# A change to a kernel

A Trainium2 kernel in raw Bass. Each change is traced through the code before it is run; then its result is given, and at the end why.

## The inputs

From the reference program:

~~~python
D_MODEL = 1024
BATCH = 1
SEQ = 512
DEPTH = 2
HEAD_DIM = 64
BLOCK = 128
DIFF_HEADS = 6
DIFF_QK_DIM = HEAD_DIM // 2
DIFF_V_DIM = HEAD_DIM
DIFF_WIDTH = DIFF_HEADS * DIFF_V_DIM
GMLP_GROUPS = 4
GMLP_GROUP_DIM = 64
GMLP_WIDTH = GMLP_GROUPS * GMLP_GROUP_DIM
CHUNK = 128
SWA_HEADS = 6
SWA_KV_HEADS = 2
SWA_GROUP = SWA_HEADS // SWA_KV_HEADS
SWA_WIDTH = SWA_HEADS * HEAD_DIM
WINDOW = 128
MIX_WIDTH = DIFF_WIDTH + GMLP_WIDTH + SWA_WIDTH
IN_SIZES = (DIFF_HEADS * 2 * DIFF_QK_DIM, DIFF_HEADS * 2 * DIFF_QK_DIM, DIFF_WIDTH,
            GMLP_WIDTH, GMLP_WIDTH,
            SWA_WIDTH, SWA_KV_HEADS * HEAD_DIM, SWA_KV_HEADS * HEAD_DIM)
IN_WIDTH = 384 + 384 + 384 + 256 + 256 + 384 + 128 + 128
D_FF = ((-(-8 * D_MODEL // 3) + 255) // 256) * 256
PLE_DIM = 256
N_ATTN_HEADS = DIFF_HEADS + SWA_HEADS
ALIBI_MAX_EXP = 8.0
EPS = 1e-6
NEG_INF = -1e30
RET_HEADS = 4
RET_DK = 128
RET_DV = 128
RET_CHUNK = 128
RET_THETA = 10000.0
DIL_HEADS = 8
DIL_DH = 64
def setup_inputs(seed=0):
    out = dict(first_inputs(seed))
    for name, value in second_inputs(seed + 1).items():
        if name != "x":
            out[name + "_2"] = value
    return out
def setup_inputs(seed=0):
    import zlib
    import numpy as np
    out = dict(_drawn_inputs(seed))
    spreads = {}
    factors = {'lam_q2': 6.723,
     'gmlp_ln_b': 4.587,
     'swa_sinks': 5.18,
     'g_ple_gate': 3.877,
     'ffn_pre_norm_2': 4.539,
     'gla_b_a_2': 5.654,
     'ffn_post_norm_2': 4.741}
    for name, (base, spread) in spreads.items():
        noise = np.random.default_rng([zlib.crc32(name.encode()), seed]).standard_normal(out[name].shape)
        drawn = base * np.exp(spread * noise) if base else spread * noise
        out[name] = __import__('jax').numpy.asarray(drawn.astype(out[name].dtype))
    for name, factor in factors.items():
        out[name] = (out[name] * factor).astype(out[name].dtype)
    return out
~~~

## The kernel

This version passes the check below. Parts that the changes do not touch are left out, as marked.

~~~python
import math
from contextlib import ExitStack
import numpy as np
import concourse.bass as bass
from concourse import mybir
F32 = mybir.dt.float32
F32R = mybir.dt.float32r
I32 = mybir.dt.int32
ACT = mybir.ActivationFunctionType
ALU = mybir.AluOpType
AX = mybir.AxisListType
P = 128
D = 1024
S = 512
# ... lines 15 to 22 left out
PLAIN, PAIRS_ST = 10, 17
BLOCK = UNIT // 2
A11, A12, S1, S3, S2, S4, A22 = range(7)
B11, T1, T2, B21, B22, T3, T4 = range(7)
# ... lines 27 to 50 left out
def linears():
    out = []
    for l in range(LAYERS):
        out += [(f"a_in{l}", 18, 18, 16 if l else 8), (f"a_out{l}", 8, 0, 9), (f"a_ffn_in{l}", PLAIN, PLAIN + PAIRS_ST, 16),
                (f"a_ffn_out{l}", FT, 0, FT), (f"a_ple_up{l}", 2, 0, 0), (f"a_gate{l}", 8, 11, 8)]
    for l in range(LAYERS):
        n, cat = ((28, 8), (25, 8))[l]
        out += [(f"b_pre_in{l}", PLAIN, PLAIN + PAIRS_ST, 8 if l else 16), (f"b_pre_out{l}", FT, 0, FT),
                (f"b_mix_in{l}", n, n, 8), (f"b_mix_out{l}", 8, 0, cat),
                (f"b_post_in{l}", PLAIN, PLAIN + PAIRS_ST, 8), (f"b_post_out{l}", FT, 0, FT)]
# ... lines 61 to 66 left out
    for name, n, banks, moving in linears():
# ... lines 68 to 89 left out
def program(nc, x_in, p_in, weights, cols_in, gmlp_in, dist_in, ident_in, rotary_in,
# ... lines 91 to 93 left out
    with ExitStack() as ctx:
# ... lines 95 to 110 left out
        w_lo, w_sum = sb_shared("w_lo", [P, RING, UNIT], F32, F32R)
# ... lines 112 to 151 left out
        bank = ctx.enter_context(nc.psum_tensor("bank", [P, 8, 512], F32))
        banks = [bank[:, i, :] for i in range(8)]
# ... lines 154 to 207 left out
        st_sum, st_hi, st_lo = sem("st_sum"), sem("st_hi"), sem("st_lo")
        st_prod, st_copy, st_u = sem("st_prod"), sem("st_copy"), sem("st_u")
        form_sum, form_hi, form_lo = sem("form_sum"), sem("form_hi"), sem("form_lo")
        gate_begun = sem("gate_begun")
# ... lines 212 to 264 left out
        FIRST = [sum(a + b for a, b in WORK[:n]) for n in range(len(WORK) + 1)]
        UNIT_SLOT, UNIT_EARLY = {}, {}
        for s in range(9, 18):
            last = 8 * (s - 8) - 1
            UNIT_SLOT[s] = max(n for n in range(SLOTS) if FIRST[n] <= last and sum(WORK[n]))
# ... lines 270 to 308 left out
        PT_ACT = [sum(pt_by_act(q) for q in range(p + 1)) for p in range(PAIRS)]
# ... lines 310 to 330 left out
        B_FIRST = [sum(a + b for a, b in B_WORK[:n]) for n in range(len(B_WORK) + 1)]
# ... lines 332 to 380 left out
            SQUARES[n], SQ[n], USED[n], STEP[n], SUMS[n] = parts, n_sq, n_used, n_step, n_sums
            n_sq += len(parts)
            n_used += len(parts) - (2 if n in TWO_STEPS else 0)
            n_step += 2 if n in TWO_STEPS else 1
            n_sums += 2 if n in TWO_STEPS else n not in DIRECT
        def part(half):
            return slice(0, S) if half is None else HALF[half]
        def blocks(half):
            return range(TB) if half is None else range(2 * half, 2 * half + 2)
        def used(name, i):
            return USED[name] + i - (name in TWO_STEPS and i > KT - 1)
        def sq_at(name, i):
            k, half = SQUARES[name][i]
            return sq[:, k % 4, part(half)]
        def summed_by_pe(name, half):
            if (name, half) == ("final", 1):
                return 3
            return KT - DIRECT.get(name, KT)
        def turned(name, half):
            return (half is not None or name not in DIRECT) and (name, half) != ("final", 1)
        def last_square(name, half):
            return SQUARES[name].index((KT - 1, half))
        GATE_ITEMS = SQUARES["a_ple0"]
        def half_before(l, name):
            return 6 * l + (3 if name == "a_gate" else 0)
        XR, n_xr = {}, 0
        for n in [f"a_{k}{l}" for l in range(LAYERS) for k in ("mix", "ffn", "ple")] + [
                f"b_{k}{l}" for l in range(LAYERS) for k in ("pre", "mix", "post")]:
            XR[n] = n_xr
            n_xr += 16 if n[0] == "a" and n[2] in "mp" or n == "b_post1" else 8
        XIN = {"a_in1": "a_ple0", "b_pre_in0": "a_ple1", "b_pre_in1": "b_post0"}
        for l in range(LAYERS):
            XIN.update({f"a_ffn_in{l}": f"a_mix{l}", f"a_gate{l}": f"a_ffn{l}", f"b_mix_in{l}": f"b_pre{l}",
                        f"b_post_in{l}": f"b_mix{l}"})
        XIN = {k: XR[v] for k, v in XIN.items()}
        FFN = {n: FT * i for i, n in enumerate(("a_ffn_in0", "a_ffn_in1", "b_pre_in0", "b_post_in0", "b_pre_in1",
                                                "b_post_in1"))}
        def ffn_no(name):
            return FFN[name.replace("out", "in")] // FT
        class Pairs:
            def __init__(self, name):
                L, i = lin[name], ffn_no(name)
                self.u0, self.e0, self.i = L.u0, L.e0, i
                self.f0 = FFN[name] + PLAIN // 2
                self.g0 = L.e0 + PLAIN
                self.sum0, self.hi0, self.lo0 = 4 * PAIRS_ST * i, (7 * PAIRS_ST + 4) * i, (7 * PAIRS_ST + 4) * i
                self.prod0, self.copy0, self.u_0 = (7 * PAIRS_ST + 3) * i, 3 * PAIRS_ST * i, PAIRS_ST * i
                self.slot0 = L.u0 + PLAIN
                self.form0 = 7 * i
                self.loads0 = (16 * ((PAIRS_ST + 1) // 2) * i, 16 * (PAIRS_ST // 2) * i)
                m = 4 if name[0] == "a" else 0
                wide = lambda t: t.rearrange("p a (b c) -> p (a b) c", c=S // 2)
                late = [wide(mvl[:, m + j:m + j + 2, :]) for j in (0, 2)]
                self.both = {B21: mvh[:, m:m + 4, :]}
                split = lambda j: mvh[:, m:m + 4, :].rearrange("p k (j c) -> p j k c", j=2)[:, j]
                def homes(y, big, scr):
                    ys = [wide(y[:, 2 * j:2 * j + 2, :]) for j in range(1, 4)]
                    tail = [wide(big[:, FT + 2 * j:FT + 2 * j + 2, :]) for j in range(3)]
                    return {B11: ys[0], T3: ys[1], T1: ys[2], B21: tail[0], B22: tail[1], T2: tail[2],
                            T4: wide(scr[:, 6:8, :])}
                self.full, self.low = homes(y, big, scr), homes(y_r, big_r, scr_r)
                tabs = [tab_r[:, 1024 * j:1024 * (j + 1)].rearrange("p (a c) -> p a c", c=S // 2) for j in range(2)]
                pair = lambda t: t.rearrange("p (s a) (b c) -> p s (a b) c", s=2, c=S // 2)
                self.normal = [pair(y[:, 2:6, :]), pair(big[:, FT:FT + 4, :])]
                self.high = {B11: wide(scr_r[:, 8:10, :]), T1: tabs[0], T2: tabs[1]}
                self.high.update({B21: split(0), B22: late[0], T3: self.low[B21], T4: self.low[B22]})
                self.low.update({B21: split(1), B22: late[1]})
            def block(self, of, form, n=1):
                at = (2 * (self.slot0 % RING) + form) % 8
                return of[:, at // 2:(at + n + 1) // 2, :].rearrange("p a b -> p (a b)")[
                    :, at % 2 * BLOCK:at % 2 * BLOCK + n * BLOCK]
            def hi(self, form, n=1):
                return self.block(w_hi, form, n)
            def lo(self, form, n=1):
                return self.block(w_lo, form, n)
            def sum(self, form, n=1):
                return self.block(w_sum, form, n)
            def raw(self, p, row, half):
                return w_raw[:, (self.slot0 + 2 * (p % 2) + row) % RING, half * BLOCK:(half + 1) * BLOCK]
# ... lines 460 to 468 stand in the diff
                return self.side_bank(p)[:, 0:S // 2] if self.wide(p) else self.side_bank(p)[:, S // 2:S]
            def sides(self, p, part):
                at = 0 if p % 2 else 2
                return bank[:, at:at + 2, part * S // 2:(part + 1) * S // 2]
        def pair_loop(eng, first, last, body):
            with eng.Fori(0, (last - first) // 2) as t:
                for j in range(2):
                    body(t, first + j)
            if (last - first) % 2:
                body(0, last - 1)
        parted = scr[:, 2:4, :]
        fifth = scr[:, 5, :].rearrange("p (a c) -> p a c", c=S // 2)
        DOWN_BEFORE = {"b_mix_in0": "b_pre_out0", "b_mix_in1": "b_pre_out1", "b_pre_in1": "b_post_out0"}
        def hidden_slot(name):
            return 0 if name[0] == "a" else 4
        Z_AT = {(4, 1): (0, 1), (5, 0): (2, 3)}
        EXP_AT, LN_AT, LOG_AT = (5, 0), (6, 0), (6, 0)
        SUM_AT = {(7 + h, 0): h for h in range(GLA_H)}
        KEY_AT = {(8 + h, 1): h for h in range(GLA_H)}
        GV_AT = {(10 + i, 0): i for i in range(8)}
        KV_AT = {(12 + 2 * h, 1): (h, 0) for h in range(GLA_H)}
        KV_AT.update({(13 + 2 * h, 0): (h, 1) for h in range(GLA_H)})
        O_AT = {(13 + 2 * h, 1): (h, 0) for h in range(GLA_H)}
        O_AT.update({(14 + 2 * h, 0): (h, 1) for h in range(GLA_H)})
        STATS_AT = {(14 + 2 * h, 1): h for h in range(GLA_H)}
        NORM_AT = {(15 + 2 * h, 0): h for h in range(GLA_H)}
        TURN_AT = {(18, 1): 0, (20, 1): 1, (22, 1): 2, (24, 0): 3}
        GATED0 = 2 * LAYERS + RET_H
        block = ctx.enter_context(nc.Block())
        @block.sync
        def _(sp):
            def load(u, slot):
                return sp.dma_start(w_raw[:, slot, :], weights[bass.ds(u, 1), :, :].rearrange("u p n -> p (u n)"))
            sp.dma_start(cols[:, :], cols_in).then_inc(cols_loaded, 16)
            for u in range(RING):
                load(u, u).then_inc(w_loaded[u], 16)
                for k in ((0,), (1,), (2, 3), (4, 5, 6, 7))[u]:
                    sp.dma_start(x[:, k, :], x_in[:, k, :]).then_inc(x_loaded[k], 16)
            sp.dma_start(ident[:, :], ident_in).then_inc(consts, 16)
            def plain(c0, c1, w0, after=None):
                for c in range(c0, min(c0 + RING, c1)) if after else ():
                    p = PAIRS_ST - 1 - (PAIRS_ST - 1 - (c - c0) // 2) % 2
                    if (c - c0) % 2:
                        sp.wait_ge(st_lo, after.lo0 + 7 * (p + 1) + 2)
                    else:
                        sp.wait_ge(st_sum, after.sum0 + 4 * (p + 1))
                    load(w0 + c, c % RING).then_inc(w_loaded[c % RING], 16)
                c0 += RING if after else 0
                turns = (c1 - c0) // RING
                if turns:
                    with sp.Fori(0, turns) as t:
                        for j in range(RING):
                            sp.wait_ge(w_lo_ready, t * RING + c0 - RING + j + 1)
                            load(t * RING + w0 + c0 + j, (c0 + j) % RING).then_inc(w_loaded[(c0 + j) % RING], 16)
                for c in range(c0 + turns * RING, c1):
                    sp.wait_ge(w_lo_ready, c - RING + 1)
                    load(w0 + c, c % RING).then_inc(w_loaded[c % RING], 16)
            def pairs(name):
                L, st = lin[name], Pairs(name)
                def load_row(t, p, row):
                    slot = (st.slot0 + 2 * (p % 2) + row) % RING
                    load(t * 4 + L.w0 + PLAIN + 2 * p + row, slot).then_inc(st_loaded[p % 2][row], 16)
                for p in range(2):
                    sp.wait_ge(w_lo_ready, L.u0 + PLAIN - RING + 2 * p + 2)
                    load_row(0, p, 0)
                    load_row(0, p, 1)
                def body(t, p):
                    if p == 2:
                        sp.wait_ge(st_lo, st.lo0 + 5)
                    else:
                        sp.wait_ge(st_sum, t * 8 + st.sum0 + 4 * (p - 1))
                    load_row(t, p, 0)
                    sp.wait_ge(st_lo, t * 14 + st.lo0 + 7 * (p - 1) + {2: 4, 3: 3}.get(p, 2))
                    load_row(t, p, 1)
                body(0, 2)
                body(0, 3)
                pair_loop(sp, 4, PAIRS_ST, body)
            c0, after = RING, None
            for name in [n for n in lin if in_pairs(n)]:
# ... lines 548 to 753 left out
        def _(act):
# ... lines 755 to 873 left out
            def ffn_in(name):
# ... lines 875 to 879 left out
                def form_high(form):
                    order = (B11, T1, T2, T3, B22, B21, T4)
# ... lines 882 to 885 left out
                def high(form, src, more=1):
                    nc.scalar.activation(st.hi(form), src, ACT.Copy).then_inc(st_hi, more)
                def raw_high(t, p, form, row, half, more=1):
                    act.wait_ge(st_loaded[p % 2][row], t * 16 + st.loads0[p % 2] + 16 * (p // 2 + 1))
                    high(form, st.raw(p, row, half), more)
                def sum_high(t, q, form, more=1):
                    act.wait_ge(st_sum, t * 8 + st.sum0 + 4 * q + (S1, S2, S4, S3).index(form) + 1)
                    high(form, st.sum(form), more)
# ... lines 894 to 911 left out
                def period(t, p):
# ... lines 913 to 922 left out
                    if p == 1:
                        silu_pair(t, 0)
                        sum_high(t, 1, S4)
# ... lines 926 to 931 left out
                    if q < PAIRS_ST:
# ... lines 933 to 940 left out
                    if q < PAIRS_ST:
# ... lines 942 to 946 left out
                    if p != 1:
                        raw_high(t, p, A22, 1, 1, 1 if q < PAIRS_ST else 3)
                    if p:
                        sixth_copy(t, p)
                    if q < PAIRS_ST:
                        sum_high(t, q, S2)
                        product_done(t, p, 5)
                        raw_high(t, q, A12, 0, 1)
# ... lines 955 to 957 left out
                    if p:
                        silu_pair(t, p)
                        if q < PAIRS_ST:
                            sum_high(t, q, S4)
                    if q == PAIRS_ST - 1:
# ... lines 963 to 965 left out
                def first_high(form, n, more=1):
                    act.wait_ge(st_sum, st.sum0 + n)
                    high(form, st.sum(form), more)
                for s in range(PLAIN - RING):
# ... lines 970 to 974 left out
                    if s == 5:
                        form_high(T1)
                        form_high(T2)
# ... lines 978 to 984 left out
                first_high(S2, 3, 2)
                raw_high(0, 0, A12, 0, 1)
                first_high(S4, 4)
                act.wait_ge(unit_done, L.u0 + PLAIN)
                form_high(B21)
# ... lines 990 to 992 left out
                pair_loop(act, 2, PAIRS_ST - 2, period)
                period(0, PAIRS_ST - 2)
                period(0, PAIRS_ST - 1)
            def down_high(in_name, i):
                c, st = lin[in_name].u0 + PLAIN + i, Pairs(in_name)
                act.wait_ge(st_prod, st.prod0 + 7 * (PAIRS_ST - 1) + (5, 7, 7, 10)[i])
# ... lines 999 to 1311 left out
        def _(dve):
# ... lines 1313 to 1382 left out
            def enter_halves(name, gain, norm, update, beside):
                L = lin[name]
                low_weights(L.u0 + 1)
                def low(k, half):
                    at = part(half)
                    dve.wait_ge(mv_hi, L.m0 + KT * half + k + 1)
                    nc.vector.scalar_tensor_tensor(out=mvl[:, k, at], in0=x[:, k, at], scalar=col(gain, k),
                                                   in1=mvh[:, k, at].bitcast(F32), op0=ALU.mult,
                                                   op1=ALU.subtract).then_inc(mv_lo, 1)
                for half in range(2):
                    spread_ready(norm, half)
                    for k in range(KT + 1):
# ... lines 1395 to 1398 left out
                        if k:
                            low(k - 1, half)
# ... lines 1401 to 1418 left out
            def enter_mixed(l):
                L, gain, mixed = lin[f"b_post_in{l}"], f"b_post{l}", add_mix(l)
                def low(k):
                    dve.wait_ge(mv_hi, L.m0 + k + 1)
                    nc.vector.scalar_tensor_tensor(out=mvl[:, k, :], in0=x[:, k, :], scalar=col(gain, k),
                                                   in1=mvh[:, k, :].bitcast(F32), op0=ALU.mult,
                                                   op1=ALU.subtract).then_inc(mv_lo, 1)
                for k in range(KT - 1):
                    mixed(k)
                low(0)
                low(1)
                mixed(KT - 1)
                for k in range(2, KT):
                    low(k)
            def ffn_in(name):
# ... lines 1434 to 1448 left out
                        scalar=col(name[:-1].replace("a_ffn_in", "a_pre_ffn").replace("_in", "") + name[-1], k),
                        in1=banks[BCAST][:, :].rearrange("p (a c) -> p a c", c=S // 2), op0=ALU.mult, op1=ALU.mult)
                    if k == 3:
                        last.then_inc(form_sum, 1)
                    if k == KT - 1:
                        last.then_inc(dve_chain, 1)
                        chain.n += 1
                def form_low(form):
                    order = (B11, T1, T2, B21, B22, T3, T4)
                    dve.wait_ge(form_hi, st.form0 + order.index(form) + 1)
                    nc.vector.tensor_tensor(st.low[form], st.full[form], st.high[form].bitcast(F32),
                                            ALU.subtract).then_inc(form_lo, 1)
                def low(form, src, more, n=1):
                    nc.vector.tensor_tensor(st.lo(form, n), src, st.hi(form, n).bitcast(F32),
                                            ALU.subtract).then_inc(st_lo, more)
                def high_ready(t, q, n):
                    dve.wait_ge(st_hi, t * 14 + st.hi0 + 7 * q + n)
                def summed(t, q, form, a, b):
                    nc.vector.tensor_tensor(st.sum(form), a, b, ALU.add).then_inc(st_sum, 1)
                def sum_ready(t, q, n):
                    dve.wait_ge(st_sum, t * 8 + st.sum0 + 4 * q + n)
                def product_done(t, p, n):
                    dve.wait_ge(st_prod, t * 14 + st.prod0 + 7 * p + n)
                def first_sum(t, q):
                    dve.wait_ge(st_loaded[q % 2][1], t * 16 + st.loads0[q % 2] + 16 * (q // 2 + 1))
                    summed(t, q, S1, st.raw(q, 1, 0), st.raw(q, 1, 1))
                def second_sum(t, q):
                    sum_ready(t, q, 1)
                    summed(t, q, S2, st.sum(S1), st.raw(q, 0, 0))
                def fourth_sum(t, q):
                    sum_ready(t, q, 2)
                    summed(t, q, S4, st.sum(S2), st.raw(q, 0, 1))
                def third_sum(t, q):
                    summed(t, q, S3, st.raw(q, 0, 0), st.raw(q, 1, 0))
                def hidden(t, p):
                    product_done(t, p + 1, 3)
                    dve.wait_ge(silu_done, t * 2 + st.f0 + p + 1)
                    dve.wait_ge(st_u, t * 2 + st.u_0 + p + 1)
                    dst = big[:, bass.ds(t * 2 + PLAIN // 2 + p, 1), :].rearrange("p a b -> p (a b)")
                    nc.vector.scalar_tensor_tensor(out=dst, in0=st.chain_bank(p)[:, :], scalar=-1.0,
                                                   in1=g1[:, p % 2, :], op0=ALU.mult,
                                                   op1=ALU.mult).then_inc(hidden_ready, 1)
                def down_low(i):
                    dve.wait_ge(mv_hi, lin[name.replace("in", "out")].m0 + i + 1)
                    at = hidden_slot(name) + i
                    nc.vector.tensor_tensor(mvl[:, at, :], big[:, i, :], mvh[:, at, :].bitcast(F32),
                                            ALU.subtract).then_inc(mv_lo, 1)
                def last_half(t, p):
                    product_done(t, p, 7)
                    chained = st.chain_bank(p)
                    nc.vector.tensor_tensor(chained[:, S // 2:S], chained[:, 0:S // 2], fifth[:, p % 2, :],
                                            ALU.add).then_inc(st_u, 1)
                def period(t, p):
                    q = p + 1
                    more = q < PAIRS_ST
                    if p == 1:
                        high_ready(t, q, 1)
                        low(S3, st.sum(S3), 1)
                    if more:
                        high_ready(t, q, 2)
                        low(A11, st.raw(q, 0, 0), 1)
                        product_done(t, p, 2)
                        first_sum(t, q)
                    else:
                        down_low(0)
                        down_low(1)
                    if p:
                        hidden(t, p - 1)
                        high_ready(t, q, 3 if p == 1 else 4)
                        low(A22, st.raw(p, 1, 1), 1 if more else 2)
                    if more:
                        product_done(t, p, 4)
                        second_sum(t, q)
                        sum_ready(t, q, 2)
                        if p > 1:
                            low(S1, st.sum(S1, 2), 2, 2)
                        elif p:
                            high_ready(t, q, 4)
                            low(S1, st.sum(S1), 1)
# ... lines 1528 to 1543 stand in the diff
                        halves = lambda a: a.rearrange("p (j c) -> p j c", j=2)
# ... lines 1545 to 1564 stand in the diff
                    for k in range(KT):
                        normal(k)
                        if k == 1:
                            unit(4)
                    full = st.full
                    dve.wait_ge(dve_chain, chain.n)
                    nc.vector.tensor_tensor(full[T1], full[B11], full[T3], ALU.subtract).then_inc(form_sum, 1)
                    unit(5)
                    dve.wait_ge(form_sum, st.form0 + 2)
                    nc.vector.scalar_tensor_tensor(out=full[T2], in0=full[T1], scalar=-1.0, in1=full[B22], op0=ALU.mult,
                                                   op1=ALU.subtract).then_inc(form_sum, 1)
                    nc.vector.tensor_tensor(full[T3], full[B22], full[T3], ALU.subtract).then_inc(form_sum, 3)
                    dve.wait_ge(form_sum, st.form0 + 3)
                    nc.vector.scalar_tensor_tensor(out=full[T4], in0=full[T2], scalar=-1.0, in1=full[B21], op0=ALU.mult,
                                                   op1=ALU.subtract).then_inc(form_sum, 1)
                    unit(6)
                    form_low(B11)
                    form_low(T1)
                    unit(7)
                    high_ready(0, 0, 2)
                    low(A11, st.raw(0, 0, 0), 2)
                    first_sum(0, 0)
                    third_sum(0, 0)
                    form_low(T2)
                    dve.wait_ge(unit_done, L.u0 + PLAIN - 1)
                    second_sum(0, 0)
                    dve.wait_ge(st_sum, st.sum0 + 3)
                    summed(0, 0, S4, st.sum(S2), st.raw(0, 0, 1))
                    high_ready(0, 0, 4)
                    low(S1, st.sum(S1, 2), 2, 2)
                    unit(8)
                    high_ready(0, 0, 7)
                    low(A12, st.raw(0, 0, 1), 1)
                    high_ready(0, 0, 8)
                    low(S2, st.sum(S2, 2), 2, 2)
                    unit(9)
                    for form in (B21, B22, T3, T4):
                        form_low(form)
                    period(0, 0)
                    period(0, 1)
                    pair_loop(dve, 2, PAIRS_ST - 2, period)
                    period(0, PAIRS_ST - 2)
                    period(0, PAIRS_ST - 1)
                    hidden(0, PAIRS_ST - 1)
                tail()
            def ffn_out(name):
                L, slot0 = lin[name], hidden_slot(name)
                def body(t, s):
                    dve.wait_ge(mv_hi, t * RING + L.m0 + s + 1)
                    src = big[:, bass.ds(t * RING + s, 1), :].rearrange("p a b -> p (a b)")
                    nc.vector.tensor_tensor(mvl[:, slot0 + s % 4, :], src, mvh[:, slot0 + s % 4, :].bitcast(F32),
                                            ALU.subtract).then_inc(mv_lo, 1)
                if name[0] == "a":
                    dve.wait_ge(p_hi, int(name[-1]) + 1)
                    nc.vector.tensor_tensor(mvl[:, 4:6, :], y[:, 0:2, :], mvh[:, 4:6, :].bitcast(F32),
                                            ALU.subtract).then_inc(p_lo, 1)
                for f in range(4, 6):
                    body(0, f)
                with dve.Fori(0, (FT - 6) // RING) as t:
                    for j in range(RING):
                        body(t, 6 + j)
            def window_low(l, b):
                dve.wait_ge(mv_hi, moved(l, f"w{b}") + 1)
                nc.vector.tensor_tensor(window_cat(mvl, b), banks[OUT][:, 0:3 * P].rearrange("p (a b) -> p a b", b=P),
                                        window_cat(mvh, b).bitcast(F32), ALU.subtract).then_inc(mv_lo, 1)
            def mixer_unit(s):
                L, m = lin["b_mix_in0"], B_TILES[s]
                src, i = banks[LIN[s % 4 if s < B_DENSE else s % 2]], s - 4
                dve.wait_ge(unit_done, L.u0 + s + 1)
                if not 0 <= i < 16:
                    nc.vector.tensor_tensor(big[:, m, :], src[:, :], rstd_b[:, :], ALU.mult).then_inc(bank_free, 1)
                    return
                cos, sin, step = (2, 3, 32) if i < 8 else (0, 1, 64)
                dve.wait_ge(tables_scaled, 2 if i < 8 else 4)
                ge(dve, rotated, i - 1)
                for p0 in range(0, P, 2 * step):
                    for a, b in ((p0, p0 + step), (p0 + step, p0)):
                        nc.vector.tensor_tensor(swapped[b:b + step, i % 2, :], src[a:a + step, :],
                                                y[a:a + step, sin, :], ALU.mult)
                nc.vector.tensor_tensor(big[:, m, :], src[:, :], y[:, cos, :], ALU.mult).then_inc(bank_free, 1)
# ... lines 1645 to 2120 left out
        def _(pe):
# ... lines 2122 to 2138 left out
            def wide(name):
                L = lin[name]
                mixed = name.startswith("b_mix_out")
                def body(t, s):
                    slot = (L.u0 + s) % RING
                    pe.wait_ge(w_lo_ready, t * RING + L.u0 + s + 1)
                    bank = mix_bank(int(name[-1]), s) if mixed else banks[LIN[s % 4]]
                    if not mixed:
                        pe.wait_ge(bank_free, t * RING + L.e0 + s - 3)
                    for k in range(8):
                        last = three(bank, slot, k, k, k == 0, k == 7)
                    last.then_inc(unit_done, 1)
                return L, body
# ... lines 2152 to 2188 left out
            def halves(norm, product):
                for half in range(2):
                    for i in range(SPLIT_FROM, KT):
                        for k in range(KT):
                            last = product(i, k, half)
# ... lines 2194 to 2200 left out
            def from_x(name, beside=None, units=None, after=None):
                L, body = wide(name)
# ... lines 2203 to 2270 left out
                        if j == 0:
                            pe.wait_ge(mv_lo, m0 + k + 1)
                        of_x(j, k)
                    if j == 0:
                        sum_squares(name)
                    if j == 2:
                        spread(name)
                done = RING
                if name in SPLIT_PRE:
                    done = RING + 1
                    pe.wait_ge(w_hi_ready, L.u0 + done)
                    pe.wait_ge(bank_free, L.e0 + done - 4)
                    low_last(banks[LIN[RING % 4]], L.u0 + RING, range(KT), True).then_inc(unit_done, 1)
                if in_pairs(name):
                    rest(L, body, done, 1)
                    s = L.n - 1
                    pe.wait_ge(w_lo_ready, L.u0 + s + 1)
                    pe.wait_ge(bank_free, L.e0 + s - 3)
                    for i in range(KT):
                        k = (hidden_slot(name) + i) % KT
                        last = three(banks[LIN[s % 4]], (L.u0 + s) % RING, k, k, i == 0, i == KT - 1)
                        if i == 3:
                            last.then_inc(mv_free, 1)
                    last.then_inc(unit_done, 1)
                    paired_units(name)
                    return
                if beside is None and units is None:
                    rest(L, body, RING)
                    return
                for s in range(RING, units or L.n):
                    if s >= done:
                        body(0, s)
                    if beside is not None:
                        beside(s)
            def paired_units(name):
                L, st = lin[name], Pairs(name)
                def product(t, p, bank, weight, n_hi, n_lo, form, begin, more=1):
                    if p == 0:
                        order = (B11, T1, T2, B21, B22, T3, T4)
                        pe.wait_ge(form_hi, st.form0 + order.index(form) + 1)
                        pe.wait_ge(form_lo, st.form0 + order.index(form) + 1)
                    pe.wait_ge(st_hi, t * 14 + st.hi0 + 7 * p + n_hi)
                    high, low = st.high[form], st.low[form]
                    both = st.both[form] if form in st.both and st.wide(p) else None
                    if both is not None:
                        whole = bank
                    for k in range(4):
                        w = st.hi(weight)[:, k * P:(k + 1) * P]
                        if both is not None:
                            nc.tensor.matmul(whole, w, both[:, k, :], start=(begin and k == 0), stop=False, skip_group_check=True)
                            continue
                        nc.tensor.matmul(bank, w, high[:, k, :], start=(begin and k == 0), stop=False,
                                         skip_group_check=True)
                        nc.tensor.matmul(bank, w, low[:, k, :], start=False, stop=False, skip_group_check=True)
                    pe.wait_ge(st_lo, t * 14 + st.lo0 + 7 * p + n_lo)
                    bank = bank[:, 0:S // 2] if both is not None else bank
                    for k in range(4):
                        w = st.lo(weight)[:, k * P:(k + 1) * P]
                        last = nc.tensor.matmul(bank, w, high[:, k, :], start=False, stop=(k == 3),
                                                skip_group_check=True)
                    last.then_inc(st_prod, more)
                def fourth(t, p, more=1):
                    pe.wait_ge(st_u, t * 2 + st.u_0 + p + 1)
                    product(t, p + 1 if p else 0, st.chain_bank(p)[:, 0:S // 2], A22, 4 if p else 11, (2 if p == PAIRS_ST - 1 else 3) if p else 11, T4,
                            False, more)
                def copied(t, p, n):
                    pe.wait_ge(st_copy, t * 6 + st.copy0 + 3 * p + n)
                def period(t, p):
                    chained, left, right = st.chain_bank(p)[:, 0:S // 2], st.side_bank(p)[:, 0:S // 2], st.right(p)
                    fifth_at, third_at = right, right
                    if st.wide(p):
                        left = st.left_bank(p)[:, :]
                    if p == 1:
                        pe.wait_ge(bank_free, st.g0)
                    elif p:
                        pe.wait_ge(hidden_ready, t * 2 + st.f0 + p - 1)
                        pe.wait_ge(bank_free, t * 2 + st.g0 + p - 1)
                    product(t, p, chained, A11, 2, 1 if p < 2 else 2, B11, True)
                    product(t, p, fifth_at, S1, 3 if p < 2 else 4, 2 if p == 1 else 4, T1, True, 1 if p else 2)
# ... lines 2350 to 2358 stand in the diff
                for p in range(2):
                    period(0, p)
                pair_loop(pe, 2, PAIRS_ST, period)
                down_first(name.replace("in", "out"), lambda: fourth(0, PAIRS_ST - 1, 3))
            def down_first(name, fourth_last):
                L, st, at = lin[name], Pairs(name.replace("out", "in")), hidden_slot(name)
                slot = L.u0 % RING
                def high(n):
                    w = w_hi[:, slot, n * P:(n + 1) * P]
                    nc.tensor.matmul(banks[BACK[n]][:, :], w, mvh[:, at, :], start=True, stop=False)
                    nc.tensor.matmul(banks[BACK[n]][:, :], w, mvl[:, at, :], start=False, stop=False)
                def low(n):
                    return nc.tensor.matmul(banks[BACK[n]][:, :], w_lo[:, slot, n * P:(n + 1) * P], mvh[:, at, :],
                                            start=False, stop=False)
                pe.wait_ge(w_hi_ready, L.u0 + 1)
                pe.wait_ge(mv_lo, L.m0 + 1)
                pe.wait_ge(bank_free, st.g0 + PAIRS_ST - 1)
                high(0)
                high(1)
                pe.wait_ge(w_lo_ready, L.u0 + 1)
                low(0)
                low(1)
                for n in (2, 5):
                    high(n)
                    low(n)
                fourth_last()
                pe.wait_ge(hidden_ready, st.f0 + PAIRS_ST - 1)
                high(3)
                low(3)
                pe.wait_ge(bank_free, L.e0 - 1)
                high(4)
                low(4)
                pe.wait_ge(bank_free, L.e0)
                high(7)
                low(7)
                pe.wait_ge(hidden_ready, st.f0 + PAIRS_ST)
                high(6)
                low(6).then_inc(unit_done, 1)
            def rest(L, body, done, tail=0):
                head = (L.n - tail - done) % RING
                for i in range(done, done + head):
                    body(0, i)
                turns = (L.n - tail - done - head) // RING
                if turns:
                    with pe.Fori(0, turns) as t:
                        for j in range(RING):
                            body(t, done + head + j)
            def last_mixed(l):
                L, i = lin[f"b_mix_out{l}"], KT - 1
                pe.wait_ge(w_lo_ready, L.u0 + i + 1)
                for k in range(KT):
                    last = three(mix_bank(l, i), (L.u0 + i) % RING, k, k, k == 0, k == KT - 1)
                    if k == RING - 1:
                        last.then_inc(mixed_free, 1)
                last.then_inc(unit_done, 1)
            def gla_out():
                L, body = wide("b_mix_out1")
                def of_cat(j, k):
                    last = three(mix_bank(1, j), (L.u0 + j) % RING, k, k, k == 0, k == KT - 1)
                    if k == KT - 1:
                        last.then_inc(unit_done, 1)
                pe.wait_ge(gla_normed, 2 * GLA_H)
                pe.wait_ge(state_ready, 7 * GLA_H)
                for k in range(KT - 3):
                    pe.wait_ge(mv_lo, L.m0 + k + 1)
                    for j in range(min(k, RING)):
                        of_cat(j, k)
                    if k < RING:
                        pe.wait_ge(w_lo_ready, L.u0 + k + 1)
                        for i in range(k + 1):
                            of_cat(k, i)
                for j in range(RING):
                    for k in range(KT - 3, KT):
                        if j == 0:
                            pe.wait_ge(mv_lo, L.m0 + k + 1)
                        of_cat(j, k)
                for i in range(RING, KT - 1):
                    if i == RING:
                        pe.wait_ge(bank_free, lin["b_mix_in1"].e0 + 25)
# ... lines 2438 to 2809 left out
            def attention_tail(l):
# ... lines 2811 to 2818 left out
                def product(i, k, half):
                    if k == 0 and half == 0:
                        pe.wait_ge(w_lo_ready, out.u0 + i + 1)
                    n = i + 3 * half
                    if k == 0 and half:
                        pe.wait_ge(y_scaled, 11 * l + BACK_A.index(BACK_A[n]) + 1)
                    return three(banks[BACK_A[n]], (out.u0 + i) % RING, k, k, k == 0, k == KT - 1, half)
                halves(f"a_out{l}", product)
            def gate_units(l):
                L = lin[f"a_gate{l}"]
                def product(i, k, half):
                    if k == 0 and half == 0:
                        pe.wait_ge(w_lo_ready, L.u0 + i + 1)
                    n = i + 3 * half
                    if k == 0:
                        pe.wait_ge(bank_free, L.e0 + n - 3)
                    return three(banks[LIN[n % 4]], (L.u0 + i) % RING, k, k, k == 0, k == KT - 1, half)
                halves(f"a_ple{l}", product)
# ... lines 2837 to 2973 left out
            for l in range(LAYERS):
                from_x(f"b_pre_in{l}", after=None if l else "a_ple1")
                down(f"b_pre_out{l}")
                if l == 0:
# ... lines 2978 to 2981 left out
                    body = wide("b_mix_out0")[1]
# ... lines 2983 to 3110 left out
~~~

## The check

Each version is built for the chip and then run in the instruction-level simulator with its race detector on. The run must end, and the outputs must be finite and agree with the reference within bounds. A version can fail by a data race, a semaphore race, a deadlock, NaN or inf, wrong values, a read of memory that it has not written, or a refusal by the build. The simulator fills memory that was never written with NaN and refuses most reads of bytes that still belong to an earlier tile.

## Change 1, to the kernel above

~~~diff
--- before.py
+++ after.py
@@ -460,9 +460,9 @@
             def chain_bank(self, p):
                 return banks[4 if p % 2 else 6]
             def side_bank(self, p):
-                return banks[7 if not self.wide(p) else 1 if p % 2 else 3]
+                return banks[(1 if p % 2 else 3) if self.wide(p) else 5 if p % 2 else 7]
             def wide(self, p):
-                return 0 < p < PAIRS_ST - 1
+                return 1 < p < PAIRS_ST - 1
             def left_bank(self, p):
                 return banks[0 if p % 2 else 2]
             def right(self, p):
@@ -1528,16 +1528,20 @@
                         else:
                             high_ready(t, q, 3)
                             low(S1, st.sum(S1), 1)
+                            last_half(t, p)
                             high_ready(t, q, 4)
                             low(A22, st.raw(p, 1, 1), 2)
-                        high_ready(t, q, 6)
-                        low(A12, st.raw(q, 0, 1), 1)
+                            fourth_sum(t, q)
+                            sum_ready(t, q, 3)
+                            high_ready(t, q, 5)
+                            low(S2, st.sum(S2), 1)
+                        if p:
+                            high_ready(t, q, 6)
+                            low(A12, st.raw(q, 0, 1), 1)
                     else:
                         low(S3, st.sum(S3), 2)
                         down_low(2)
                         down_low(3)
-                    if p == 0:
-                        last_half(t, p)
                     product_done(t, p, 6)
                     dve.wait_ge(st_copy, t * 6 + st.copy0 + 3 * p + 3)
                     if st.wide(p):
@@ -1545,20 +1549,26 @@
                         g, b = halves(g1[:, p % 2, :]), halves(parted[:, (p + 1) % 2, :])
                         nc.vector.tensor_tensor(g, st.sides(p, 0), b, ALU.add).then_inc(gate_begun, 1)
                         fourth_sum(t, q)
-                        dve.wait_ge(gate_begun, t * 2 + (PAIRS_ST - 2) * st.i + p)
+                        dve.wait_ge(gate_begun, t * 2 + (PAIRS_ST - 3) * st.i + p - 1)
                         gate = g1[:, p % 2, 0:S // 2]
                         nc.vector.tensor_tensor(gate, st.left_bank(p)[:, S // 2:S], gate, ALU.add).then_inc(bank_free, 1)
                     else:
                         nc.vector.tensor_tensor(g1[:, p % 2, :], st.side_bank(p)[:, :], parted[:, (p + 1) % 2, :],
                                                 ALU.add).then_inc(bank_free, 1)
-                        if more:
+                        if more and p:
                             fourth_sum(t, q)
                     if p:
                         last_half(t, p)
+                    if p == 0:
+                        high_ready(t, q, 6)
+                        low(A12, st.raw(q, 0, 1), 1)
                     if more:
                         third_sum(t, q)
                         high_ready(t, q, 7)
-                        low(S2, st.sum(S2, 2), 2, 2)
+                        if p:
+                            low(S2, st.sum(S2, 2), 2, 2)
+                        else:
+                            low(S4, st.sum(S4), 1)
                 def tail():
                     for s in range(4):
                         unit(s)
@@ -2350,9 +2360,9 @@
                     if p:
                         fourth(t, p - 1)
                     copied(t, p, 1)
-                    product(t, p, chained, S2, 5 if p else 6, 7, T2, False)
+                    product(t, p, chained, S2, 5 if p else 6, 5 if p == 1 else 7, T2, False)
                     copied(t, p, 2)
-                    product(t, p, left, A12, 6 if p else 7, 5, B21, st.wide(p))
+                    product(t, p, left, A12, 6 if p else 7, 6 if p == 1 else 5, B21, st.wide(p))
                     product(t, p, third_at, S4, 7 if p else 8, 7, B22, False)
                     copied(t, p, 3)
                     product(t, p, chained, S3, 8 if p else 4, (4, 8)[p] if p < 2 else 11, T3, False)
~~~

### Trace

**Step 1, the hunks.**
- Hunk 1: `wide(p)` loses p=1. `side_bank` of a narrow pair becomes bank 5 for odd p and 7 for even p.
- Hunk 2a (DVE `period`, p=0): `last_half`, `fourth_sum` and a single-block `low(S2)` move into the first `else:`. `low(A12)` moves later. The old `last_half` at p=0 is removed.
- Hunk 2b: the `gate_begun` wait becomes `(PAIRS_ST - 3) * st.i + p - 1`. `fourth_sum` in the narrow branch runs only for `more and p`. The tail does `low(S4)` alone at p=0.
- Hunk 3 (PE): the `n_lo` of S2 becomes 5 and of A12 becomes 6 at p=1.

**Step 2, which p is wide.** PAIRS_ST is 17, so wide is now 2..15. The DVE loop `pair_loop(dve, 2, PAIRS_ST - 2, period)` covers 2..13 in six turns plus `body(0, 14)`, then calls 15 and 16. PE's loop 2..17 covers 2..15 in seven turns, then `body(0, 16)`. Bodies are traced with p=2 and 3, both wide, so no turn mixes forms.

**Step 3, `gate_begun`.** It is incremented once per wide pair: 14 per FFN, which is PAIRS_ST-3. At p=2, i=0 the wait is for 1; at p=3, 2; at p=15, 14; with i=1, p=2 it is 15. Each equals the increment just issued. `bank_free` still rises once per period in either branch, so `t * 2 + st.g0 + p - 1` keeps its meaning.

**Step 4, `st_lo` counted.** Before period 0: A11 with 2, S1/S3 with 2 (4), A12 (5), S2/S4 (7). Period 0 now gives A11 8, S1 9, A22 +2 = 11, S2 12, A12 13, S4 14. The total is 14 as before. PE at p=1 waits at lo0+7+n: A11 n=1 (8), S1 n=2 (9), S2 n=5 (12), A12 n=6 (13), S4 n=7 (14). S3 with n=8 is 15, from `if p == 1: ... low(S3, st.sum(S3), 1)`. `fourth(0)` uses 11 with base p=0, reached by A22. All match. Sync waits lo0+5 (A12 of pair 0) and lo0+11 (A22 of pair 0) are also still exact.

**Step 5, `st_hi` order.** Pair 0: A11 2, S1 and S3 to 4, S2 +2 = 6, A12 7, S4 8. For q=1: A11 9, S1 10, A22 of pair 0 11, S2 12, A12 13, S4 14. ACT's printed order is A22, `sum_high(t, q, S2)`, `raw_high(t, q, A12, 0, 1)`, then S4 at the start of period 1. DVE's `high_ready(t, q, 5)` before `low(S2)` is 12, `6` is 13, `7` is 14; each names its own form.

**Step 6, `st_sum` order.** q=1 still runs S1, S2, S4, S3: `fourth_sum` in the `else`, `third_sum` at the end, with no second `fourth_sum` because of `if more and p`. p=1 is narrow and does its own `fourth_sum` there; p=16 has `more` false. Four sums per pair remain.

**Step 7, can the early work overwrite something still read?** `fourth_sum(1)` rewrites the S4 block of `w_sum`. ACT's read of the old one was hi=8, and DVE has waited for 9 to 11. DVE's own read was in `low(S2, st.sum(S2, 2), 2, 2)`, before `second_sum`, whose `st_sum` increment `fourth_sum` waits for in `sum_ready(t, q, 2)`. It reads `raw(1, 0, 1)`, whose row 0 ACT waited for before A11 (9).

`low(S2)` rewrites `w_lo` S2. PE's products of p=0 count A11 1, S1 3, S2 4, A12 5, S4 6, S3 7, and `product_done(t, p, 4)` precedes `second_sum`. The same block is therefore free. The late `low(A12)` and `low(S4)` follow `product_done(t, p, 6)`.

Does an earlier `st_sum` 3 let ACT overwrite `w_hi` S4 while PE reads it? `last_half` comes first and waits `product_done(t, p, 7)`, so PE's S4 is finished.

**Step 8, raw slots.** The load of pair 3 row 0 waits `st_sum` 8, the `third_sum(1)`. The late `low(A12)` of `raw(1, 0, 1)` stands before `third_sum` on the VectorE queue, which the Trainium skill's tensor engine page calls strict FIFO. The release still follows the last reader.

**Step 9, does the early `last_half(0)` close a cycle?** It needs PE's S3 at p=0. That needs the lows up to 7 and form lows, all done before period 0, and `copied(t, p, 3)`. ACT's printed waits up to there are `st_sum` S1 and S2 of q=1, both issued by DVE before `last_half`, A22's load and `product_done(t, p, 5)`. The lines holding the copies themselves are left out. Neither S2's nor A12's high needs A22's low. PE at p=0 has no `fourth`. After that DVE meets `high_ready(q, 4)`, already on its way. `high_ready(q, 7)` follows `silu_pair(0)`, and the gate of p=0 has been incremented by then. No printed cycle.

Does `last_half` read `fifth` before it is copied? PE waits all three copies before S3, so product 7 covers it.

**Step 10, bank 5 at p=1.** Right is bank 5 columns 256:512, left 0:256. S1 starts with `True`, A12 with `st.wide(p)` = False, S4 False. By the Trainium skill's PSUM page, a first matmul clears the written bits of the whole bank over its quadrants; A12's first matmul thus finds clear bits in columns 0:256 and overwrites. S4 accumulates on S1, as intended by `third_at`. S1 is not restarted after A12, so nothing is lost.

`both` is None at p=1, and `high[B21]`/`low[B21]` are `split(0)`/`split(1)`, the same bytes of `mvh`; all three terms are formed. The gate adds `side_bank(p)[:, :]` to `parted`, left then right, the same layout as the wide halves.

**Step 11, who else holds bank 5?** The bank names LIN, BCAST, BACK are defined in left-out lines. Earlier readers on DVE (such as `normal` from `banks[BCAST]`) precede the `low(A11)` of period 0, which PE awaits as lo 8; earlier ACT readers precede hi 9. PE's S1 at p=1 waits lo 9 and hi 10. Afterwards no printed pair writes bank 5: wide ones use 0 to 3, chains 4 and 6. `down_first` waits `bank_free` g0+16-0 at 16 counts, past p=1's gate.

Correction to that figure: `st.g0 + PAIRS_ST - 1` is g0+16, the gates of p=0..15, so p=1's gate is still included.

**Step 12, PSUM collisions.** At p=1 PE writes left in bank 5 only after `copied(t, p, 2)`, and DVE reads bank 5 after product 6 and copy 3, when PE goes on to bank 4 and then 6. `last_half(0)` touches bank 6 while PE works in 4 and 5; `fourth(0)` returns to 6 only after `st_u`. ACT's source addresses for the copies are left out; whether they follow `st.right(p)` cannot be read here.

**Step 13, weighing.** No count, overwrite or cycle fails in the printed lines. The riskiest new access is PE's S1 into bank 5 at p=1, closed by the `st_hi`/`st_lo` waits in `product`; the early `fourth_sum` is closed by `last_half`'s `product_done(t, p, 7)`. What remains is the unseen ACT copying. The forecast is a pass.

Verdict before the run: it passes the check (chance of passing: 82 in 100).

### Result

The version passed the check.

## Why change 1 passed

A near version failed with a data race:

~~~text
RaceCondition: Single-core race (core 0)
READ(w_lo_as_51) without proper synchronization with prior op WRITE(w_lo) which is DVE instruction #467, but this READ is only synchronized with DVE instructions through #463.
Prior Instruction I-7870 : DVE TensorTensor wait:S[st_hi]>=12 out=[dt.float32r@w_lo_set+2048:[[4096, 128], [1, 512]]] in=[dt.float32@w_lo_as_51_set+2048:[[4096, 128], [1, 512]], dt.float32@w_hi_set+2048:[[4096, 128], [1, 512]]] op=AluOpType.subtract  update:S[st_lo]++1
[cut]
~~~

From that version to this one:

~~~diff
--- before.py
+++ after.py
@@ -1532,4 +1532,6 @@
                             high_ready(t, q, 4)
                             low(A22, st.raw(p, 1, 1), 2)
+                            fourth_sum(t, q)
+                            sum_ready(t, q, 3)
                             high_ready(t, q, 5)
                             low(S2, st.sum(S2), 1)
@@ -1554,5 +1556,5 @@
                         nc.vector.tensor_tensor(g1[:, p % 2, :], st.side_bank(p)[:, :], parted[:, (p + 1) % 2, :],
                                                 ALU.add).then_inc(bank_free, 1)
-                        if more:
+                        if more and p:
                             fourth_sum(t, q)
                     if p:
~~~

The easiest place to break is p=0, where `low(S2, st.sum(S2), 1)` now runs early. `w_lo, w_sum = sb_shared("w_lo", [P, RING, UNIT], F32, F32R)` gives one block two names, so this subtraction overwrites the S2 sum in place. The message shows it: output and first input both sit at offset 2048, with `st_hi>=12`, which is 7+5 for q=1.

`fourth_sum` reads `st.sum(S2)`. The passing version issues it first, and `sum_ready(t, q, 3)` waits for its increment before the overwrite.

In the near version `fourth_sum` stood later, in the narrow gate branch, with `sum_ready(t, q, 2)` as its own wait. No wait ordered it after the in-place write. The message names that write and a read through `w_lo_as_51`; the reader is likely `fourth_sum`, since its line is cut. A wait there would order the accesses but supply low parts instead of the sum (not run). The second hunk, `if more and p:`, drops that late call at p=0.

The rule comes from the code (aliasing) and the message; the Trainium skill's VectorE page likewise says the DRAIN does not make a same-engine read-after-write safe.

The new S4 sum lands on bytes PE read for pair 0. `product_done(t, p, 7)` in the preceding `last_half` covers that.

On a chip. No chip run of this version is shown, and a pass in the simulator leaves that open.

The trace in hindsight. The forecast was right. Steps 4 to 7 decided it: the counts recompute, and step 7 found the guard `product_done(t, p, 7)` on the S4 block. One detail is wrong: step 9 counts ACT's wait on S1 of q=1 among the printed ones, but that line is left out. Step 7 is incomplete: it treats `w_sum` and `w_lo` as separate, so it never asks whether `low(S2)` destroys the sum that `fourth_sum` reads, nor names `sum_ready(t, q, 3)` as the guard. Step 13 inherits that gap. Steps 9, 11 and 12 rested on left-out ACT copies and bank names; the pass settles those doubts for the simulator only.

To carry over. When a split into high and low parts is moved earlier and its output shares bytes with its input, check that every other reader of the input has been issued and waited for before the overwrite.
